# A change to a kernel

A Trainium2 kernel in raw Bass. Each change is traced through the code before it is run; then its result is given, and at the end why.

## The inputs

From the reference program:

~~~python
D_MODEL = 1024
BATCH = 1
SEQ = 256
DEPTH = 2
N_MIXERS = 2
N_POOL_LAYERS = (DEPTH + 1) // 2
N_ATTN_LAYERS = DEPTH // 2
POOL_WINDOWS = (2, 4, 8, 16)
N_POOL_GROUPS = len(POOL_WINDOWS)
POOL_GROUP_DIM = D_MODEL // N_POOL_GROUPS
HEAD_DIM = 64
N_Q_HEADS = D_MODEL // HEAD_DIM
N_KV_HEADS = 4
GQA_GROUP = N_Q_HEADS // N_KV_HEADS
WINDOW = 128
BLOCK = 128
ROPE_THETA = 500000.0
ROT_DIM = HEAD_DIM // 4
D_FF = 2816
LN_EPS = 1e-5
DEEPNORM_ALPHA = (2 * DEPTH) ** 0.25
DEEPNORM_BETA = (8 * DEPTH) ** -0.25
NEG_INF = -1e30
kernel_name = "hybrid_pool_swa_sink_macaron_deepnorm"
_drawn_inputs = setup_inputs
def setup_inputs(seed: int = 0) -> dict:
    key = jax.random.key(seed)
    ks = jax.random.split(key, 16)
    f32 = jnp.float32
    D, F = D_MODEL, D_FF
    QKV = (N_Q_HEADS + 2 * N_KV_HEADS) * HEAD_DIM
    x = jax.random.normal(ks[0], (BATCH, SEQ, D), f32)
    offs = jax.random.randint(ks[1], (BATCH, 1), 0, 1024, dtype=jnp.int32)
    positions = jnp.arange(SEQ, dtype=jnp.int32)[None, :] + offs
    ln_g = 1.0 + 0.02 * jax.random.normal(ks[2], (DEPTH, 3, D), f32)
    ln_b = 0.02 * jax.random.normal(ks[3], (DEPTH, 3, D), f32)
    ffn_w_gate = jax.random.normal(ks[4], (DEPTH, 2, D, F), f32) * D ** -0.5
    ffn_w_up = jax.random.normal(ks[5], (DEPTH, 2, D, F), f32) * D ** -0.5
    ffn_w_down = jax.random.normal(ks[6], (DEPTH, 2, F, D), f32) * (F ** -0.5 * DEEPNORM_BETA)
    pool_w = jax.random.normal(ks[7], (N_POOL_LAYERS, N_POOL_GROUPS, POOL_GROUP_DIM, POOL_GROUP_DIM), f32) * (POOL_GROUP_DIM ** -0.5 * DEEPNORM_BETA)
    pool_b = 0.01 * jax.random.normal(ks[8], (N_POOL_LAYERS, D), f32)
    pool_scale = 1.0 + 0.1 * jax.random.normal(ks[9], (N_POOL_LAYERS, D), f32)
    attn_w_qkv = jax.random.normal(ks[10], (N_ATTN_LAYERS, D, QKV), f32) * D ** -0.5
    attn_b_qkv = 0.01 * jax.random.normal(ks[11], (N_ATTN_LAYERS, QKV), f32)
    attn_sinks = 0.5 * jax.random.normal(ks[12], (N_ATTN_LAYERS, N_Q_HEADS), f32)
    attn_w_o = jax.random.normal(ks[13], (N_ATTN_LAYERS, N_Q_HEADS * HEAD_DIM, D), f32) * ((N_Q_HEADS * HEAD_DIM) ** -0.5 * DEEPNORM_BETA)
    attn_b_o = 0.01 * jax.random.normal(ks[14], (N_ATTN_LAYERS, D), f32)
    return {"x": x, "positions": positions, "ln_g": ln_g, "ln_b": ln_b,
            "ffn_w_gate": ffn_w_gate, "ffn_w_up": ffn_w_up, "ffn_w_down": ffn_w_down,
            "pool_w": pool_w, "pool_b": pool_b, "pool_scale": pool_scale,
            "attn_w_qkv": attn_w_qkv, "attn_b_qkv": attn_b_qkv, "attn_sinks": attn_sinks,
            "attn_w_o": attn_w_o, "attn_b_o": attn_b_o}
def setup_inputs(seed=0):
    import zlib
    import numpy as np
    out = dict(_drawn_inputs(seed))
    spreads = {}
    factors = {'pool_b': 8.0, 'attn_b_qkv': 8.0, 'attn_sinks': 8.0, 'attn_b_o': 8.0}
    for name, (base, spread) in spreads.items():
        noise = np.random.default_rng([zlib.crc32(name.encode()), seed]).standard_normal(out[name].shape)
        drawn = base * np.exp(spread * noise) if base else spread * noise
        out[name] = __import__('jax').numpy.asarray(drawn.astype(out[name].dtype))
    for name, factor in factors.items():
        out[name] = (out[name] * factor).astype(out[name].dtype)
    return out
~~~

## The kernel

This version passes the check below. Parts that the changes do not touch are left out, as marked.

~~~python
import math
from contextlib import ExitStack
import numpy as np
import concourse.bass as bass
from concourse import mybir
P = 128
D = 1024
S = 256
F = 2816
KT = D // P
TT = S // P
UNITS = F // P
FFNS = 4
HD = 64
NQ = 16
NKV = 4
ROT = 16
HALF = ROT // 2
THETA = 500000.0
WINDOWS = (2, 4, 8, 16)
GC = D // len(WINDOWS)
ALPHA = 4.0 ** 0.25
EPS = 1e-5
SCALE = HD ** -0.5
NEG = -1e30
LAST = 3
QKV_UNITS = 6
POOL_UNITS = 2
WO_UNITS = 8
RAW_UNITS = 1
FIRST = 2
WIDE = UNITS - 3
G0 = [0, UNITS, 2 * UNITS, 3 * UNITS + QKV_UNITS]
D0 = [0, UNITS + POOL_UNITS, 2 * UNITS + POOL_UNITS, 3 * UNITS + POOL_UNITS + WO_UNITS]
G_QKV = 3 * UNITS
D_POOL = UNITS
D_WO = 3 * UNITS + POOL_UNITS
X0 = [g - RAW_UNITS for g in G0]
X_QKV = G_QKV - RAW_UNITS
EXTRA = 2
G_SLOTS = 3
D_SLOTS = 4
T_EVENT = {1: 1, 2: 2, 3: 3, 4: 4}
SQUARED = {1: 1, 2: 1, 3: 1, 4: 1, 5: 0}
FFN_NORM = [0, 2, 3, 5]
FFN_EVENT = [0, 1, 2, 4]
QKV_EVENT = 3
def trunk_kernel(nc, x, positions, ln_g, ln_b, w_gate, w_up, w_down, pool_w, pool_b, pool_scale,
# ... lines 49 to 52 left out
    ALU = mybir.AluOpType
    ACT = mybir.ActivationFunctionType
    AX = mybir.AxisListType
    with ExitStack() as ctx:
        def sb(name, shape, dt=f32):
            return ctx.enter_context(nc.sbuf_tensor(name, shape, dt))
        def sem(name):
            return ctx.enter_context(nc.semaphore(name))
# ... lines 61 to 67 left out
        xT_hi, xT_lo = xT[:, :, 0, :], xT[:, :, 1, :]
# ... lines 69 to 105 left out
        ps = ctx.enter_context(nc.psum_tensor("ps", [P, 8, 512], f32))
        ACC = [[ps[:, 2 * t + h, :] for h in range(2)] for t in range(TT)]
        WORK = 4
# ... lines 109 to 170 left out
        pT_ps = sem("pT_ps")
        pT_a = sem("pT_a")
        pT_v = sem("pT_v")
        oT_ps = sem("oT_ps")
        oT_hi_done = sem("oT_hi_done")
        oT_lo_done = sem("oT_lo_done")
        y_done = sem("y_done")
        out_done = sem("out_done")
        WO_AT = ((), (), (2, 3), (), (4, 5), (6,), (7,), ())
        K_PARTS, K_HALVES = ((0, 2), (2, 4), (4, 8)), ((0, 4), (4, 8))
        K_UP = ((0, 4), (4, 6), (6, 8))
        TASKS = [(g, n) for g in range(NKV) for n in range(TT)]
        def ln_scale(n):
            return aux[:, 0:D] if n == 1 else gb[:, 0, :]
        def ln_offset(n):
            return kx[:, 0:D] if n == 1 else aux[:, 0:D] if n == 4 else gb[:, 1, :]
        def square_count(n):
            return sum(m <= n for m in SQUARED)
        def d_count(E):
            return E - (POOL_UNITS if E > D_POOL else 0)
        def pool_raw(j):
            return raw_d[:, (D_POOL // 2) % 2, j, :]
        def after(eng, s, value):
            if not isinstance(value, int) or value > 0:
                eng.wait_ge(s, value)
        def raw_unit(G, half):
            c = raw_g[:, (G // 2) % 2, half, :].rearrange("p (k f) -> p k f", k=KT)
            return c[:, :, (G % 2) * P:(G % 2 + 1) * P]
        def raw_qkv(G, half):
            return raw_g[:, (G // 2) % 2, G % 2, half * 1024:(half + 1) * 1024].rearrange("p (k f) -> p k f", k=KT)
        def g_slot(f, u):
            if f is None:
                return (0, EXTRA, 1, 0, 1, 0)[u]
            if f > 0 and u == 1:
                return EXTRA
            return (u == 0) * (f > 1) if f > 0 and u < 2 else (u - 1) % 2 if f == 1 else u % 2
        def next_splits(f, u, it):
            if 1 <= u < UNITS - 2:
                return [(f, u + 2, it)]
            if f in (1, 2) and u == UNITS - 2:
                return [next_first(f, 0)]
            return []
        def next_first(f, u):
            return (f + 1 if f != 2 else None, u)
        def hT_bank():
            return ACC[0][0].rearrange("p (u s) -> p u s", u=2)
        def tokens_bank(t):
            return ps[:, WORK + 2 + t, :].rearrange("p (u m f) -> p u m f", u=2, m=2)
        def g_half(buf, slot, half):
            return buf[:, slot, half * 1024:(half + 1) * 1024].rearrange("p (k f) -> p k f", k=KT)
        def direct(f, u):
            return u in (0, UNITS - 1) or f > 0 and u == 1
        def split_unit(f, u):
            return (X_QKV + u, G_QKV + u, raw_qkv) if f is None else (X0[f] + u, G0[f] + u, raw_unit)
        def unit_bank(u, m):
            return ps[:, WORK + 2 * (u % 2) + m, :]
        def x_bank(e, t, q):
            return ps[:, WORK + 2 * t + q, :] if e == QKV_EVENT else ACC[t][q]
# ... lines 229 to 233 left out
        def _(sp):
# ... lines 235 to 240 left out
            def load_gate_up(f, c, it=0):
                C = G0[f] // 2 + c
                if f == 0 and c == 2:
                    sp.wait_ge(g_used, RAW_UNITS)
                if f > 0 or c >= 2:
                    sp.wait_ge(g_lo_done, 2 * (X0[f] + 2 * c - 2) + 8 * it)
                dst = raw_g[:, C % 2, :, :].rearrange("p m (k f) -> p m k f", k=KT)
                for m, w in enumerate((gate_v, up_v)):
                    sp.dma_start(dst[:, m], w[f, :, :, bass.ds(2 * P * c + 4 * P * it, 2 * P)]).then_inc(g_in[C % 2], 16)
            def load_down(f, c, it=0):
                E = D0[f] // 2 + c
                after(sp, d_lo_done, d_count(2 * (E - 1)) + 4 * it)
                if E == D_POOL // 2 + 2:
                    sp.wait_ge(acc_done, 8)
                for m in range(2):
                    sp.dma_start(raw_d[:, E % 2, m, :], down_v[f, :, bass.ds(2 * c + m + 4 * it, 1), :].rearrange("p a d -> p (a d)")).then_inc(d_in[E % 2], 16)
            def load_d(E, srcs):
                after(sp, d_lo_done, d_count(2 * (E - 1)))
                for m, src in enumerate(srcs):
                    dst = raw_d[:, E % 2, m, :]
                    sp.dma_start(dst.rearrange("p (g d) -> p g d", g=4) if len(src.shape) == 3 else dst, src).then_inc(d_in[E % 2], 16)
            def load_first(m, k0, k1, s):
                dst = raw_g[:, 0, m, :].rearrange("p (k f) -> p k f", k=KT)
                sp.dma_start(dst[:, k0:k1, :], (gate_v, up_v)[m][0, :, k0:k1, 0:2 * P]).then_inc(s, 16)
# ... lines 265 to 278 left out
            for f in range(FFNS):
# ... lines 280 to 292 left out
                if f == 2:
                    for i, j in enumerate((2, 0, 1)):
                        C = G_QKV // 2 + i
# ... lines 296 to 311 left out
        def _(gp):
# ... lines 313 to 320 left out
            def load_scale(n):
                gp.dma_start(ln_scale(n), ln_g[n // 3, n % 3:n % 3 + 1, :].to_broadcast([P, D])).then_inc(scale_in, 16)
            def load_offset(n):
                gp.dma_start(ln_offset(n), ln_b[n // 3, n % 3:n % 3 + 1, :].to_broadcast([P, D])).then_inc(offset_in, 16)
            def low_half(f, u, half):
                X, G, src = split_unit(f, u)
                gp.wait_ge(g_hi_done, 2 * X + half + 1)
                gp.wait_ge(g_lo_done, 2 * X + half)
                gp.tensor_tensor(g_half(g_lo, g_slot(f, u), half), src(G, half), g_half(g_hi, g_slot(f, u), half).bitcast(f32),
                                 ALU.subtract).then_inc(g_lo_done, 1)
            def attention_pool():
                gp.dma_start(gb[:, 0, :], b_o[0:1, :].to_broadcast([P, D])).then_inc(b_o_in, 16)
                sink(0)
                sink(1)
                gp.wait_ge(res_done, 2)
                load_scale(4)
                for i in range(2, len(TASKS)):
                    if i == 4:
                        gp.wait_ge(qkv_sb, 6)
                        load_offset(4)
                    sink(i)
                low_half(3, 1, 1)
            def sink(i):
                g = TASKS[i][0]
                if i == 0:
                    gp.wait_ge(small_in, 32)
                    gp.wait_ge(h_lo_done, 3 * UNITS)
                elif i > 1:
                    gp.wait_ge(e_done, i - 1)
                gp.tensor_copy(sc[i % 2][:, :, P].rearrange("p (e a) -> p e a", e=2),
                               sinkb[:, 4 * g:4 * g + 4].rearrange("p (a e) -> p e a", e=2)).then_inc(sink_in, 1)
# ... lines 352 to 376 left out
                    gp.dma_start(aux[:, 0:1536], b_qkv[0:1, :].to_broadcast([P, 1536])).then_inc(aux_in, 16)
                elif n == 4:
                    attention_pool()
                for t in range(TT):
                    if n == 0:
                        if t == 1:
                            gp.wait_ge(xn_done, 2)
                        low_half(1, 1, t)
                    elif t == 0 and n in (2, 3):
                        low_half(*next_first(n - 1, 1), 1)
                    gp.wait_ge(stat_done, 2 * n + t + 1)
                    gp.tensor_tensor(rstd[:, t, 1:2], rstd[:, t, 0:1], mhalf[:, :], ALU.pow).then_inc(rstd_done, 1)
        def attention_act(act, g_split, d_split):
            def wo_split(k):
                d_split(D_WO + k)
            def duplicate(t):
                act.wait_ge(qkv_sb, t + 1)
                act.activation(kd[:, t, :, 1, :], kd[:, t, :, 0, :], ACT.Copy).then_inc(dup_done, 1)
            def transposed(c, t):
                act.wait_ge(qkT_ps, 2 * c + t + 1)
                bank = ps[:, (2 if c == 2 else WORK + 2) + t, :].rearrange("p (a s) -> p a s", a=4)
                if c == 0:
                    act.activation(kT[:, :, t * P:(t + 1) * P], bank, ACT.Copy).then_inc(qkT_done, 1)
                else:
                    act.activation(qT[:, 4 * c - 4:4 * c, t * P:(t + 1) * P], bank, ACT.Copy, scale=SCALE).then_inc(qkT_done, 1)
            def diag(i):
                g, n = TASKS[i]
                if n == 1:
                    act.wait_ge(s_done, i + 1)
                    after(act, pT_ps, i - 1)
                    act.activation(sc[i % 2][:, :, 0:P], two_banks[:, :, P:2 * P], ACT.Copy).then_inc(diag_done, 1)
            def exps(i):
                act.wait_ge(m_done, i + 1)
                for h in range(4):
                    ins = act.activation(sc[i % 2][:, h, :], sc[i % 2][:, h, :], ACT.Exp, bias=sm[:, i % 2, 1, h:h + 1],
                                         accum_out=sm[:, i % 2, 3, h:h + 1])
                ins.then_inc(e_done, 1)
            def pT_copy(i):
                if TASKS[i][1] == 0:
                    act.wait_ge(pT_ps, i + 1)
                    act.activation(pT0[:, :, :], ps[:, WORK + 2, :].rearrange("p (h q) -> p h q", h=4), ACT.Copy).then_inc(pT_a, 1)
            def o_hi(i):
                g, n = TASKS[i]
                act.wait_ge(oT_ps, i + 1)
                act.activation(xT_hi[:, 2 * g:2 * g + 2, n * P:(n + 1) * P], ps[:, WORK + 3, 0:2 * P].rearrange("p (a q) -> p a q", a=2),
                               ACT.Copy).then_inc(oT_hi_done, 1)
            g_split(None, 2)
            duplicate(0)
            g_split(None, 3)
            duplicate(1)
            wo_split(0)
            wo_split(1)
            g_split(None, 4)
            transposed(0, 0)
            transposed(0, 1)
            transposed(1, 0)
            g_split(None, 5)
            act.activation(sm[:, 0, 5, 0:1], mhalf[:, :], ACT.Exp)
            transposed(1, 1)
            exps(0)
            diag(1)
            for i in range(len(TASKS)):
                if i >= 1:
                    o_hi(i - 1)
                if i in (0, 2, 6):
                    pT_copy(i)
                if i == 2:
                    transposed(2, 1)
                if i + 1 < len(TASKS):
                    exps(i + 1)
                if i == 4:
                    pT_copy(i)
                if i + 2 < len(TASKS):
                    diag(i + 2)
                if i == 1:
# ... lines 452 to 456 left out
            g_split(3, 1)
            o_hi(len(TASKS) - 1)
            act.activation(sm[:, 0, 5, 0:1], mhalf[:, :], ACT.Silu)
        @block.scalar
        def _(act):
            def g_split(f, u, it=0, halves=(0, 1)):
                X, G, src = split_unit(f, u)
                if halves[0] == 0:
                    if f == 0 and u == 1:
                        for s in gate_in[0:3]:
                            act.wait_ge(s, 16)
                    elif f == 0 and u == 2:
                        act.wait_ge(gate_in[3], 16)
                    else:
                        act.wait_ge(g_in[(G // 2) % 2], 32 * (G // 4 + 1) + 32 * it)
                    if f is None:
                        after(act, g_used, G_QKV + (-1, -2, 0, 1, 3, 4)[u])
                    elif f == 0:
                        after(act, g_used, 0 if u < 3 else G - 1 + 4 * it)
                    else:
                        after(act, g_used, G0[f] + ((-1, -2, 0, 2) if f == 2 else (-1, 0, 0, 2))[u] if u < 4 else G - 1 + 4 * it)
                for half in halves:
                    if f == 0 and u in (1, 2) and half == 1:
                        if u == 1:
                            act.wait_ge(up_low_in, 16)
                        act.wait_ge(g_in[u - 1], 32)
                    act.activation(g_half(g_hi, g_slot(f, u), half), src(G, half), ACT.Copy).then_inc(g_hi_done, 1)
            def d_split(E, it=0):
                if E == 0:
                    act.wait_ge(unit0_in[0], 16)
                else:
                    act.wait_ge(d_in[(E // 2) % 2], 32 * (E // 4 + 1) + 32 * it)
                after(act, d_used, E - D_SLOTS + 1 + 4 * it)
                act.activation(d_hi[:, E % D_SLOTS, :], raw_d[:, (E // 2) % 2, E % 2, :], ACT.Copy).then_inc(d_hi_done, 1)
            def silu_of(f, u, it=0):
                if direct(f, u):
                    act.wait_ge(g_used, G0[f] + u + 1)
                    gate = unit_bank(u, 0)[:, 0:S]
                else:
                    act.wait_ge(gu_done, WIDE * f + u + 4 * it)
                    gate = gu[:, u % 2, 0, :]
                act.activation(gu[:, u % 2, 0, :], gate, ACT.Silu).then_inc(silu_done, 1)
            def low_of(f, u, it=0):
                act.wait_ge(g_used, G0[f] + u + 1 + 4 * it)
                both = ps[:, WORK + 2 * (u % 2):WORK + 2 * (u % 2) + 2, :]
                act.activation(gu[:, u % 2, :, :], both[:, :, S:2 * S], ACT.Copy).then_inc(low_done, 1)
            def h_hi_of(f, u, it=0):
                act.wait_ge(hf_done, UNITS * f + u + 1 + 4 * it)
                act.activation(hT_hi[:, (D0[f] + u) % D_SLOTS, :], hf[:, u % 2, :], ACT.Copy).then_inc(h_hi_done, 1)
            def unit(f, u, it=0):
                ahead = next_splits(f, u, it)
# ... lines 508 to 533 left out
            def silu_tokens(f, t):
                act.wait_ge(*((tokens_done, f) if t == 0 else (g_used, G0[f] + 2)))
                act.activation(gu[:, t, 0, :].rearrange("p (u f) -> p u f", u=2), tokens_bank(t)[:, :, 0, :], ACT.Silu).then_inc(silu_done, 1)
            def first_units(f):
                d_split(D0[f])
                d_split(D0[f] + 1)
                silu_tokens(f, 1)
                g_split(f, 3, halves=(0,))
                act.wait_ge(hT_ps, 2 * f)
                slot = D0[f] % D_SLOTS
                act.activation(hT_hi[:, slot:slot + 2, :], hT_bank(), ACT.Copy).then_inc(h_hi_done, 2)
                g_split(f, 3, halves=(1,))
                d_split(D0[f] + 2)
            def squares(n):
                t = SQUARED[n]
                act.wait_ge(mean_done, square_count(n))
                act.activation(squares_out, xn[:, t, :], ACT.Square, bias=mv[:, t, 1:2], scale=1.0 / 32,
                               accum_out=rstd[:, t, 0:1]).then_inc(var_done, 1)
            def channel_major(e, between=None):
                if e == 0:
                    for t in range(TT):
                        act.wait_ge(tr_done, 2 * t + 2)
                        act.activation(xf[:, t, 4:8, :], x_bank(0, t, 1).rearrange("p (k s) -> p k s", k=4), ACT.Copy).then_inc(xf_up_done, 1)
                for t in range(TT):
                    for q in range(2):
# ... lines 559 to 561 left out
                        act.activation(xT_hi[:, 4 * q:4 * q + 4, t * P:(t + 1) * P], x_bank(e, t, q).rearrange("p (k s) -> p k s", k=4),
                                       ACT.Copy).then_inc(x_hi_done, 1)
                    if t == 0 and between:
                        between()
            def enter(f):
                def between():
                    g_split(f, FIRST, halves=(0,))
                    squares(FFN_EVENT[f])
                    g_split(f, FIRST, halves=(1,))
                channel_major(FFN_EVENT[f], between)
                silu_tokens(f, 0)
# ... lines 573 to 576 left out
            for f in range(FFNS):
# ... lines 578 to 593 left out
                if f == 0:
                    act.wait_ge(d_scaled, POOL_UNITS)
                    for t in range(TT):
                        for c in range(2):
                            act.wait_ge(u_done, 2 * t + c + 1)
                            act.activation(uT[t][:, 4 * c:4 * c + 4, :], ps[:, WORK + 2 * t + c, :].rearrange("p (k s) -> p k s", k=4),
                                           ACT.Copy).then_inc(u_sb, 1)
                    enter(1)
                if f == 1:
# ... lines 603 to 609 left out
        def rotary_tables(dve, link):
# ... lines 611 to 618 left out
            A = [ang[:, i] for i in range(8)]
# ... lines 620 to 637 left out
        def attention_dve(dve, link, g_split, d_split, residual_bias):
            def rotate(v, tmp_a, tmp_b, heads, t):
                cos, sin, nsin = (rot[:, t, c, :].rearrange("p (a j) -> p a j", a=1).to_broadcast([P, heads, HALF]) for c in range(3))
                lo, hi = v[:, :, 0:HALF], v[:, :, HALF:ROT]
                dve.tensor_tensor(tmp_a[:, :, 0:HALF], lo, cos, ALU.mult)
                dve.tensor_tensor(tmp_a[:, :, HALF:ROT], hi, cos, ALU.mult)
                dve.tensor_tensor(tmp_b[:, :, 0:HALF], hi, nsin, ALU.mult)
                link(dve.tensor_tensor(tmp_b[:, :, HALF:ROT], lo, sin, ALU.mult))
                return dve.tensor_tensor(v[:, :, 0:ROT], tmp_a, tmp_b, ALU.add)
            def chunk(c, t):
# ... lines 648 to 654 left out
                else:
                    lo = 512 * (c - 1)
                    flat, heads = q_sb[:, t, :], 8
                    v = flat.rearrange("p (h d) -> p h d", h=8)
                    if c == 2:
                        dve.wait_ge(qkT_ps, 2 + t + 1)
                    link(dve.tensor_tensor(flat, src, aux[:, lo:lo + 512], ALU.add))
                after(dve, qkv_sb, 2 * c + t)
                tmp = rtmp[:, :, 0:heads, :]
                rotate(v, tmp[:, 0], tmp[:, 1], heads, t).then_inc(qkv_sb, 1)
            def scores(i):
                g, n = TASKS[i]
                s = sc[i % 2]
                if n == 0:
                    dve.wait_ge(s_done, i + 1)
                    after(dve, pT_ps, i - 1)
                    ins = dve.tensor_tensor(s[:, :, 0:P], two_banks[:, :, 0:P], cst[:, 1:2, :].to_broadcast([P, 4, P]), ALU.add)
                else:
                    dve.wait_ge(diag_done, g + 1)
                    ins = dve.copy_predicated(s[:, :, 0:P], cst[:, 2:3, :].bitcast(i32).to_broadcast([P, 4, P]), two_banks[:, :, 0:P])
                ins.then_inc(s_sb, 1)
            def maxima(i):
                s = sc[i % 2]
                dve.wait_ge(s_sb, i + 1)
                dve.wait_ge(sink_in, i + 1)
                dve.tensor_reduce(sm[:, i % 2, 1, :], s[:, :, :], axis=AX.X, op=ALU.max, negate=True).then_inc(m_done, 1)
            def probabilities(i):
                st = sm[:, i % 2]
                dve.wait_ge(e_done, i + 1)
                link(dve.reciprocal(st[:, 0, :], st[:, 3, :]))
                dve.tensor_tensor(sc[i % 2][:, :, 0:P], sc[i % 2][:, :, 0:P], st[:, 0, :].rearrange("p (h a) -> p h a", a=1).to_broadcast([P, 4, P]), ALU.mult).then_inc(p_done, 1)
            def pT_masked(i):
                if TASKS[i][1] == 1:
                    dve.wait_ge(pT_ps, i + 1)
                    src = ps[:, WORK + 2, :].rearrange("p (h q) -> p h q", h=4)
                    dve.tensor_tensor(pT1[:, 1], src, cst[:, 3:4, :].to_broadcast([P, 4, P]), ALU.mult)
                    dve.tensor_tensor(pT1[:, 0], src, prevT[:, :, :].to_broadcast([P, 4, P]), ALU.mult).then_inc(pT_v, 1)
            def o_lo(i):
                g, n = TASKS[i]
                dve.wait_ge(oT_hi_done, i + 1)
                at = slice(2 * g, 2 * g + 2), slice(n * P, (n + 1) * P)
                dve.tensor_tensor(xT_lo[:, at[0], at[1]], ps[:, WORK + 3, 0:2 * P].rearrange("p (a q) -> p a q", a=2),
                                  xT_hi[:, at[0], at[1]].bitcast(f32), ALU.subtract).then_inc(oT_lo_done, 1)
            dve.wait_ge(sin_done, 1)
            link(dve.tensor_scalar(rot[:, :, 2, :], rot[:, :, 1, :], -1.0, None, ALU.mult))
            dve.wait_ge(aux_in, 48)
            dve.wait_ge(cst_in, 16)
            dve.wait_ge(x_lo_done, 4 * QKV_EVENT + 4)
            link(dve.tensor_scalar(prevT[:, 0, :], cst[:, 3, :], -1.0, 1.0, ALU.mult, ALU.add))
            chunk(0, 0)
            g_split(None, 2)
            chunk(0, 1)
            g_split(None, 3)
            d_split(D_WO)
            d_split(D_WO + 1)
            g_split(None, 4)
            dve.wait_ge(b_o_in, 16)
            chunk(1, 0)
            residual_bias(0, gb[:, 0, :])
            chunk(1, 1)
            g_split(None, 5, halves=(0,))
            scores(0)
            maxima(0)
            g_split(None, 5, halves=(1,))
            probabilities(0)
            scores(1)
            maxima(1)
            residual_bias(1, gb[:, 0, :])
            for i in range(len(TASKS)):
                if i >= 1:
                    o_lo(i - 1)
                if i == 6:
                    g_split(3, 0, halves=(1,))
                pT_masked(i)
                if TASKS[i][1] == 0:
                    if i + 2 < len(TASKS):
                        scores(i + 2)
                        maxima(i + 2)
                    probabilities(i + 1)
                    if i == 0:
                        chunk(2, 0)
                elif i == 1:
# ... lines 737 to 739 left out
                    maxima(3)
                elif i + 2 < len(TASKS):
                    probabilities(i + 1)
                    scores(i + 2)
                    maxima(i + 2)
                for k in WO_AT[i]:
                    d_split(D_WO + k)
                if i == 3:
                    g_split(3, 0, halves=(0,))
            g_split(3, 1, halves=(0,))
            return lambda: o_lo(len(TASKS) - 1)
        @block.vector
        def _(dve):
            count = [0]
            def note(ins):
                count[0] += 1
                ins.then_inc(order, 1)
                return count[0]
            def link(ins):
                dve.wait_ge(order, note(ins))
            def g_split(f, u, it=0, halves=(0, 1)):
                X, G, src = split_unit(f, u)
                for half in halves:
                    dve.wait_ge(g_hi_done, 2 * X + half + 1 + 8 * it)
                    dve.tensor_tensor(g_half(g_lo, g_slot(f, u), half), src(G, half), g_half(g_hi, g_slot(f, u), half).bitcast(f32), ALU.subtract).then_inc(g_lo_done, 1)
            def d_split(E, it=0):
                dve.wait_ge(d_hi_done, d_count(E) + 1 + 4 * it)
                dve.tensor_tensor(d_lo[:, E % D_SLOTS, :], raw_d[:, (E // 2) % 2, E % 2, :], d_hi[:, E % D_SLOTS, :].bitcast(f32), ALU.subtract).then_inc(d_lo_done, 1)
            def gate_up_sum(f, u, it=0):
                dve.wait_ge(low_done, WIDE * f + u + 4 * it)
                both = ps[:, WORK + 2 * (u % 2):WORK + 2 * (u % 2) + 2, :]
                dve.tensor_tensor(gu[:, u % 2, :, :], both[:, :, 0:S], gu[:, u % 2, :, :], ALU.add).then_inc(gu_done, 1)
            def h_of(f, u, it=0):
                dve.wait_ge(silu_done, UNITS * f + u + 1 + 4 * it)
                up = unit_bank(u, 1)[:, 0:S] if direct(f, u) else gu[:, u % 2, 1, :]
                dve.tensor_tensor(hf[:, u % 2, :], gu[:, u % 2, 0, :], up, ALU.mult).then_inc(hf_done, 1)
            def h_lo_of(f, u, it=0):
                dve.wait_ge(h_hi_done, UNITS * f + u + 1 + 4 * it)
                slot = (D0[f] + u) % D_SLOTS
                dve.tensor_tensor(hT_lo[:, slot, :], hf[:, u % 2, :], hT_hi[:, slot, :].bitcast(f32), ALU.subtract).then_inc(h_lo_done, 1)
            def unit(f, u, it=0):
                ahead = next_splits(f, u, it)
# ... lines 782 to 803 left out
            def h_tokens(f, t):
                dve.wait_ge(silu_done, UNITS * f + t + 1)
                dve.tensor_tensor(hf[:, t, :].rearrange("p (u f) -> p u f", u=2), gu[:, t, 0, :].rearrange("p (u f) -> p u f", u=2),
                                  tokens_bank(t)[:, :, 1, :], ALU.mult).then_inc(hf_done, 1)
            def first_units(f):
                d_split(D0[f])
                h_tokens(f, 1)
                d_split(D0[f] + 1)
                g_split(f, 3, halves=(0,))
                dve.wait_ge(h_hi_done, UNITS * f + 2)
                slot = D0[f] % D_SLOTS
                dve.tensor_tensor(hT_lo[:, slot:slot + 2, :], hT_bank(), hT_hi[:, slot:slot + 2, :].bitcast(f32), ALU.subtract).then_inc(h_lo_done, 2)
                g_split(f, 3, halves=(1,))
                d_split(D0[f] + 2)
            def enter(f, last_low=None):
                e = FFN_EVENT[f]
                layer_norm(e, lambda: x_lo(e, 0), last_low)
                x_lo(e, 1)
                h_tokens(f, 0)
                g_split(f, FIRST)
            HALVES = [slice(512 * h, 512 * (h + 1)) for h in range(2)]
            def residual_sum(n, t, h):
                coef = (1.0 if n in (1, 4) else 0.5) / ALPHA
                dve.wait_ge(acc_done, 4 * n + 2 * t + h + 1)
                if n == 4:
                    dve.wait_ge(res_done, t + 1)
                total = {"accum_out": sums[:, h:h + 1]} if SQUARED.get(n) == t else {}
                link(dve.scalar_tensor_tensor(xn[:, t, HALVES[h]], ACC[t][h], coef, xn[:, t, HALVES[h]], ALU.mult, ALU.add, **total))
            def mean(n, t):
                for h in range(2):
                    residual_sum(n, t, h)
                dve.tensor_scalar(mv[:, t, 1:2], sums[:, 0:1], sums[:, 1:2], -1.0 / (32 * D), ALU.add, ALU.mult).then_inc(mean_done, 1)
                link(dve.tensor_scalar(mv[:, t, 0:1], sums[:, 0:1], sums[:, 1:2], 1.0 / D, ALU.add, ALU.mult))
            def squared_variance(n, t):
                dve.wait_ge(var_done, square_count(n))
                dve.tensor_scalar(rstd[:, t, 0:1], rstd[:, t, 0:1], EPS / ALPHA ** 2, None, ALU.add).then_inc(stat_done, 1)
            def half_stats(n, t, h):
                residual_sum(n, t, h)
                note(dve.bn_stats(stats[:, h, :], xn[:, t, HALVES[h]]))
            def variance(n, t, last_low=None):
                if last_low:
                    last_low()
                dve.wait_ge(order, count[0])
                link(dve.bn_aggr(mv[:, t, :], stats[:, :, :].rearrange("p a b -> p (a b)")))
                dve.tensor_scalar(rstd[:, t, 0:1], mv[:, t, 1:2], EPS / ALPHA ** 2, None, ALU.add).then_inc(stat_done, 1)
            def centre(n, t):
                if t == 0:
                    dve.wait_ge(scale_in, 16 * (n + 1))
                for h in range(2):
                    out_ = centred[:, HALVES[h]] if n == 5 and t == 0 else xn[:, t, HALVES[h]]
                    dve.scalar_tensor_tensor(out_, xn[:, t, HALVES[h]], mv[:, t, 0:1], ln_scale(n)[:, HALVES[h]],
                                             ALU.subtract, ALU.mult).then_inc(cen_done, 1)
            def scale(n, t):
                if t == 0:
                    if n == 0:
                        dve.wait_ge(bias_done, 3)
                    else:
                        dve.wait_ge(offset_in, 16 * (n + 1))
                dve.wait_ge(rstd_done, 2 * n + t + 1)
                for h in range(2):
                    dve.wait_ge(cen_done, 4 * n + 2 * t + h + 1)
                    in_ = centred[:, HALVES[h]] if n == 5 and t == 0 else xn[:, t, HALVES[h]]
                    dve.scalar_tensor_tensor(xn[:, t, HALVES[h]], in_, rstd[:, t, 1:2], ln_offset(n)[:, HALVES[h]],
                                             ALU.mult, ALU.add).then_inc(xn_done if n < 5 else y_done, 1)
# ... lines 868 to 881 left out
            def last_norm(n):
                mean(n, 0)
                centre(n, 0)
                squared_variance(n, 0)
                half_stats(n, 1, 0)
                scale(n, 0)
                half_stats(n, 1, 1)
                variance(n, 1)
                centre(n, 1)
                scale(n, 1)
            def x_lo(e, t):
                for q in range(2):
                    dve.wait_ge(x_hi_done, 4 * e + 2 * t + q + 1)
                    at = slice(4 * q, 4 * q + 4), slice(t * P, (t + 1) * P)
                    dve.tensor_tensor(xT_lo[:, at[0], at[1]], x_bank(e, t, q).rearrange("p (k s) -> p k s", k=4), xT_hi[:, at[0], at[1]].bitcast(f32),
                                      ALU.subtract).then_inc(x_lo_done, 1)
            def residual_bias(t, bias):
                dve.scalar_tensor_tensor(xn[:, t, :], bias, 1.0 / ALPHA, xn[:, t, :], ALU.mult, ALU.add).then_inc(res_done, 1)
# ... lines 900 to 934 left out
        def pool_maps(pe, t, groups):
            if t == 0:
                pe.wait_ge(d_scaled, POOL_UNITS)
            for g in groups:
                if g % 2 == 0:
                    pe.wait_ge(u_sb, 2 * t + g // 2 + 1)
                for j in range(2):
                    ins = pe.matmul(ACC[t][g // 2][:, (g % 2) * GC:(g % 2 + 1) * GC], uT[t][:, 2 * g + j, :],
                                    pool_raw(j)[:, g * GC:(g + 1) * GC], start=j == 0, stop=j == 1)
                if g % 2 == 1:
                    ins.then_inc(acc_done, 1)
        def pool_pe(pe, last_down):
            def means(t, src, columns, first, last):
                for k in range(KT):
                    if k % 4 == 0 and t == src:
                        pe.wait_ge(xn_done, 2 * t + k // 4 + 1)
                    out_ = ps[:, WORK + 2 * t + k // 4, (k % 4) * P:(k % 4 + 1) * P]
                    ins = pe.matmul(out_, xn[:, src, k * P:(k + 1) * P], band[:, k // 2, columns:columns + P],
                                    start=first and k % 4 == 0, stop=last and k % 4 == 3)
                    if t == 1 and src == 0 and k == 0:
                        ins.then_inc(d_used, 1)
                    elif last and k % 4 == 3:
                        ins.then_inc(u_done, 1)
# ... lines 958 to 965 left out
        def attention_pe(pe, three, down, transposes, last_down):
            ident = cst[:, 0, :]
            e = QKV_EVENT
            def qkv(c, half, t, used=False, part=None, d_counted=False, lows=range(4)):
                X, slot = X_QKV + 2 * c + half, g_slot(None, 2 * c + half)
                bank = ps[:, (2 * c + t) % 4, :]
                tok = slice(t * P, (t + 1) * P)
                if part != 1:
                    if c == 0:
                        pe.wait_ge(x_hi_done, 4 * e + 2 * t + half + 1)
                    if c == 2 and half == 0:
                        pe.wait_ge(qkv_sb, t + 1)
                    for j in range(4):
                        if t == 0 and j % 2 == 0:
                            pe.wait_ge(g_lo_done, 2 * X + j // 2 + 1)
                        w_hi, w_lo = (b[:, slot, 512 * j:512 * (j + 1)] for b in (g_hi, g_lo))
                        k = 4 * half + j
                        ins = pe.matmul(bank, xT_hi[:, k, tok], w_hi, start=k == 0, stop=False)
                        if j == 0 and (used or d_counted):
                            ins.then_inc(d_used if d_counted else g_used, 1)
                        pe.matmul(bank, xT_hi[:, k, tok], w_lo, start=False, stop=False)
                if part != 0:
                    if c == 0:
                        pe.wait_ge(x_lo_done, 4 * e + 2 * t + half + 1)
                    for j in lows:
                        k = 4 * half + j
                        last = pe.matmul(bank, xT_lo[:, k, tok], g_hi[:, slot, 512 * j:512 * (j + 1)], start=False, stop=k == KT - 1)
                    return last
            def to_channels(c, t, used=False):
                if c == 0:
                    pe.wait_ge(dup_done, t + 1)
                    pe.wait_ge(x_lo_done, 4 * e + 4)
                else:
                    pe.wait_ge(qkv_sb, 2 * c + t + 1)
                    if c == 1:
                        pe.wait_ge(qkT_done, t + 1)
                for j in range(4):
                    src = kd[:, t, j, :, :].rearrange("p e d -> p (e d)") if c == 0 else q_sb[:, t, P * j:P * (j + 1)]
                    last = pe.transpose(ps[:, (2 if c == 2 else WORK + 2) + t, P * j:P * (j + 1)], src, ident)
                    if j == 0 and used:
                        last.then_inc(g_used, 1)
                last.then_inc(qkT_ps, 1)
            def scores(i):
                g, n = TASKS[i]
                if i == 0:
                    pe.wait_ge(hf_done, 3 * UNITS)
                if i in (0, 1, 4, 5):
                    pe.wait_ge(qkT_done, {0: 3, 1: 4, 4: 5, 5: 6}[i])
                after(pe, s_sb, i)
                for a in range(2):
                    for e in range(2):
                        rows = slice(HD * e, HD * (e + 1))
                        last = pe.matmul(two_banks[:, 2 * e + a, 0:(n + 1) * P], qT[rows, 2 * g + a, n * P:(n + 1) * P],
                                         kT[rows, g, 0:(n + 1) * P], start=True, stop=True)
                last.then_inc(s_done, 1)
            def probs_T(i):
                if i == 0:
                    pe.wait_ge(qkT_done, 3)
                pe.wait_ge(p_done, i + 1)
                for h in range(4):
                    last = pe.transpose(ps[:, WORK + 2, P * h:P * (h + 1)], sc[i % 2][:, h, 0:P], ident)
                last.then_inc(pT_ps, 1)
            def values(i):
                g, n = TASKS[i]
                pe.wait_ge(pT_a if n == 0 else pT_v, g + 1)
                after(pe, oT_lo_done, i)
                if i == 0:
                    pe.wait_ge(qkT_done, 4)
                parts = [(vd[:, 0, g, :], pT0[:, :, :])] if n == 0 else [(vd[:, t, g, :], pT1[:, t]) for t in range(TT)]
                for j, (v, p) in enumerate(parts):
                    for e in range(2):
                        last = pe.matmul(ps[HD * e:HD * (e + 1), WORK + 3, 0:2 * P], v, p[:, 2 * e:2 * e + 2, :].rearrange("p a q -> p (a q)"),
                                         start=j == 0, stop=j == len(parts) - 1)
                        if i == 1 and j == 0 and e == 0:
                            last.then_inc(g_used, 1)
                last.then_inc(oT_ps, 1)
            def wo(k, ts=(0, 1), hs=(0, 1)):
                if ts[0] == 0:
                    pe.wait_ge(oT_lo_done, 2 * (k // 2) + (2 if ts[-1] == 1 else 1))
                    if k == 0:
                        pe.wait_ge(qkT_done, 6)
                else:
                    pe.wait_ge(oT_lo_done, 2 * (k // 2) + 2)
                down(D_WO + k, xT_hi[:, k, :], xT_lo[:, k, :], ts, k == 0, k == WO_UNITS - 1, hs=hs)
            transposes(e, 0)
            last_down(2)
            qkv(0, 0, 0, part=0, d_counted=True)
            qkv(0, 1, 0, part=0)
            qkv(0, 0, 0, part=1)
            qkv(0, 1, 0, part=1, lows=range(2))
            transposes(e, 1)
            qkv(0, 1, 0, part=1, lows=range(2, 4)).then_inc(qkv_done, 1)
            qkv(0, 0, 1).then_inc(g_used, 1)
            qkv(0, 1, 1).then_inc(qkv_done, 1)
            qkv(1, 0, 0, used=True)
            qkv(1, 0, 1).then_inc(g_used, 1)
# ... lines 1062 to 1072 left out
            probs_T(0)
            scores(2)
            qkv(2, 1, 0, part=1).then_inc(qkv_done, 1)
            values(0)
            scores(3)
            probs_T(1)
            qkv(2, 1, 1).then_inc(qkv_done, 1)
            to_channels(2, 0)
            values(1)
            scores(4)
            probs_T(2)
            to_channels(2, 1)
            values(2)
            wo(0)
            for i in range(3, len(TASKS)):
                if i + 2 < len(TASKS):
                    scores(i + 2)
                probs_T(i)
                if i < 6:
                    wo(i - 2)
                else:
                    wo(4, (i - 6,))
                if i == 7:
                    for h in range(2):
                        for k in (6, 7):
                            wo(k, (0,), hs=(h,))
                values(i)
                if i == 6:
                    wo(5, (0,))
            wo(5, (1,))
            for h in range(2):
                for k in range(6, 8 - h):
                    wo(k, (1,), hs=(h,))
        @block.tensor
        def _(pe):
            ident = cst[:, 0, :]
            def three(out_, l_hi, l_lo, r_hi, r_lo, start, stop):
                pe.matmul(out_, l_hi, r_hi, start=start, stop=False)
                pe.matmul(out_, l_hi, r_lo, start=False, stop=False)
                return pe.matmul(out_, l_lo, r_hi, start=False, stop=stop)
            def raw_gate():
                for part, (k0, k1) in enumerate(K_PARTS):
                    pe.wait_ge(gate_in[part], 16)
                    if part != 1:
                        pe.wait_ge((xf_lo_done, xf_up_done)[k0 // 4], 2)
                    for k in range(k0, k1):
                        pe.matmul(unit_bank(0, 0)[:, 0:S], raw_unit(0, 0)[:, k, :], xf[:, :, k, :], start=k == 0, stop=k == KT - 1)
            def raw_up():
                pe.wait_ge(up_low_in, 16)
                for k in range(KT):
                    if k == 4:
                        pe.wait_ge(g_in[0], 32)
                    last = pe.matmul(unit_bank(0, 1)[:, 0:S], raw_unit(0, 1)[:, k, :], xf[:, :, k, :], start=k == 0, stop=k == KT - 1)
                last.then_inc(g_used, 1)
            def gate_up_tokens(f, t, part=None):
                e, first = FFN_EVENT[f], g_slot(f, 0)
                out_, tok = ps[:, WORK + 2 + t, :], slice(t * P, (t + 1) * P)
                w_hi, w_lo = (b[:, first:EXTRA + 1:EXTRA - first, :].rearrange("p u (m k f) -> p u m k f", m=2, k=KT) for b in (g_hi, g_lo))
                if t == 0 and part == 0:
                    pe.wait_ge(g_lo_done, 2 * (X0[f] + 2))
                for k in range(KT if part != 1 else 0):
                    if k % 4 == 0:
                        pe.wait_ge(x_hi_done, 4 * e + 2 * t + k // 4 + 1)
                    ins = pe.matmul(out_, xT_hi[:, k, tok], w_hi[:, :, :, k, :], start=k == 0, stop=False)
                    if f > 1 and t == 0 and k == 0:
                        ins.then_inc(d_used, 1)
# ... lines 1139 to 1147 left out
            def h_transposes(f, t):
                pe.wait_ge(hf_done, UNITS * f + t + 1)
                for u in range(2):
                    last = pe.transpose(hT_bank()[:, u, t * P:(t + 1) * P], hf[:, t, u * P:(u + 1) * P], ident)
                last.then_inc(hT_ps, 1)
            def gate_up(f, u, it=0, ms=(0, 1)):
# ... lines 1154 to 1172 left out
                if ms[-1] == 1:
                    last.then_inc(g_used, 1)
            def down(E, l_hi, l_lo, ts, first, final, it=0, hs=(0, 1)):
                if ts[0] == 0:
                    pe.wait_ge(d_lo_done, d_count(E) + 1 + 4 * it)
                for t in ts:
                    for h in hs:
                        w_hi, w_lo = (b[:, E % D_SLOTS, 512 * h:512 * (h + 1)] for b in (d_hi, d_lo))
                        tok = slice(t * P, (t + 1) * P)
                        last = three(ACC[t][h], l_hi[:, tok], l_lo[:, tok], w_hi, w_lo, first, final)
                        if final:
                            last.then_inc(acc_done, 1)
                if not final and ts[-1] == TT - 1 and hs[-1] == 1:
                    last.then_inc(d_used, 1)
            def ffn_down(f, u, ts=(0, 1), it=0, hs=(0, 1)):
                if ts[0] == 0:
                    pe.wait_ge(h_lo_done, UNITS * f + u + 1 + 4 * it)
                if u == 0:
                    pe.wait_ge(x_lo_done, 4 * FFN_EVENT[f] + 4)
                E = D0[f] + u
                final = u == UNITS - 1
                down(E, hT_hi[:, E % D_SLOTS, :], hT_lo[:, E % D_SLOTS, :], ts, u == 0, final, it, hs)
            def last_down(f):
                ffn_down(f, UNITS - 1, (1,), hs=(1,))
            def transposes(e, t, used=0):
                for q in range(2):
                    pe.wait_ge(*((xn_done, 4 * e + 2 * t + q + 1) if e > 0 else (x_in[t], 16)))
                    for k in range(4 * q, 4 * q + 4):
                        last = pe.transpose(x_bank(e, t, q)[:, (k % 4) * P:(k % 4 + 1) * P], xn[:, t, k * P:(k + 1) * P], ident)
                        if k == 0 and used:
                            last.then_inc(d_used, used)
                    last.then_inc(tr_done, 1)
# ... lines 1205 to 1259 left out
_INS = ["x", "positions", "ln_g", "ln_b", "ffn_w_gate", "ffn_w_up", "ffn_w_down", "pool_w", "pool_b", "pool_scale",
        "attn_w_qkv", "attn_b_qkv", "attn_sinks", "attn_w_o", "attn_b_o"]
def pool_bands():
    full = np.zeros((4, S, S), np.float64)
    for g, win in enumerate(WINDOWS):
        for s in range(S):
            lo = max(s + 1 - win, 0)
            full[g, lo:s + 1, s] = 1.0 / (s + 1 - lo)
            full[g, s, s] -= 1.0
    return np.concatenate([full[:, :P, :], full[:, P:, P:]], axis=2).astype(np.float32)
def attention_masks():
    q, j = np.arange(P)[:, None], np.arange(P)[None, :]
    eye = (q == j)
    return np.stack([eye, (j > q) * NEG, j > q, j >= q]).astype(np.float32)
def kernel(**inputs):
# ... lines 1275 to 1279 left out
    for name, a in named:
        a = np.ascontiguousarray(a)
        arrays[f"in_{name}"] = a
        args.append(nc.dram_tensor(f"in_{name}", a.shape, mybir.dt.from_np(a.dtype), kind="ExternalInput").ap())
    args.append(nc.dram_tensor("out_y", (1, S, D), mybir.dt.float32, kind="ExternalOutput").ap())
# ... lines 1285 to 1288 left out
~~~

## The check

Each version is built for the chip and then run in the instruction-level simulator with its race detector on. The run must end, and the outputs must be finite and agree with the reference within bounds. A version can fail by a data race, a semaphore race, a deadlock, NaN or inf, wrong values, a read of memory that it has not written, or a refusal by the build. The simulator fills memory that was never written with NaN and refuses most reads of bytes that still belong to an earlier tile.

## Change 1, to the kernel above

~~~diff
--- before.py
+++ after.py
@@ -417,8 +417,8 @@
                     act.activation(pT0[:, :, :], ps[:, WORK + 2, :].rearrange("p (h q) -> p h q", h=4), ACT.Copy).then_inc(pT_a, 1)
             def o_hi(i):
                 g, n = TASKS[i]
-                act.wait_ge(oT_ps, i + 1)
-                act.activation(xT_hi[:, 2 * g:2 * g + 2, n * P:(n + 1) * P], ps[:, WORK + 3, 0:2 * P].rearrange("p (a q) -> p a q", a=2),
+                act.wait_ge(oT_ps, i + (2 if i in (2, 4) else 1))
+                act.activation(xT_hi[:, 2 * g:2 * g + 2, n * P:(n + 1) * P], ps[:, WORK + 3, 2 * P * n:2 * P * (n + 1)].rearrange("p (a q) -> p a q", a=2),
                                ACT.Copy).then_inc(oT_hi_done, 1)
             g_split(None, 2)
             duplicate(0)
@@ -436,7 +436,9 @@
             exps(0)
             diag(1)
             for i in range(len(TASKS)):
-                if i >= 1:
+                if i >= 1 and i not in (3, 5):
+                    if i in (4, 6):
+                        o_hi(i - 2)
                     o_hi(i - 1)
                 if i in (0, 2, 6):
                     pT_copy(i)
@@ -693,7 +695,7 @@
                 g, n = TASKS[i]
                 dve.wait_ge(oT_hi_done, i + 1)
                 at = slice(2 * g, 2 * g + 2), slice(n * P, (n + 1) * P)
-                dve.tensor_tensor(xT_lo[:, at[0], at[1]], ps[:, WORK + 3, 0:2 * P].rearrange("p (a q) -> p a q", a=2),
+                dve.tensor_tensor(xT_lo[:, at[0], at[1]], ps[:, WORK + 3, 2 * P * n:2 * P * (n + 1)].rearrange("p (a q) -> p a q", a=2),
                                   xT_hi[:, at[0], at[1]].bitcast(f32), ALU.subtract).then_inc(oT_lo_done, 1)
             dve.wait_ge(sin_done, 1)
             link(dve.tensor_scalar(rot[:, :, 2, :], rot[:, :, 1, :], -1.0, None, ALU.mult))
@@ -721,7 +723,9 @@
             maxima(1)
             residual_bias(1, gb[:, 0, :])
             for i in range(len(TASKS)):
-                if i >= 1:
+                if i >= 1 and i not in (3, 5):
+                    if i in (4, 6):
+                        o_lo(i - 2)
                     o_lo(i - 1)
                 if i == 6:
                     g_split(3, 0, halves=(1,))
@@ -1022,31 +1026,31 @@
                 if i == 0:
                     pe.wait_ge(qkT_done, 3)
                 pe.wait_ge(p_done, i + 1)
+                if i in (3, 5):
+                    pe.wait_ge(pT_a, i // 2 + 1)
                 for h in range(4):
                     last = pe.transpose(ps[:, WORK + 2, P * h:P * (h + 1)], sc[i % 2][:, h, 0:P], ident)
                 last.then_inc(pT_ps, 1)
             def values(i):
                 g, n = TASKS[i]
                 pe.wait_ge(pT_a if n == 0 else pT_v, g + 1)
-                after(pe, oT_lo_done, i)
+                after(pe, oT_lo_done, i - n)
                 if i == 0:
                     pe.wait_ge(qkT_done, 4)
                 parts = [(vd[:, 0, g, :], pT0[:, :, :])] if n == 0 else [(vd[:, t, g, :], pT1[:, t]) for t in range(TT)]
                 for j, (v, p) in enumerate(parts):
                     for e in range(2):
-                        last = pe.matmul(ps[HD * e:HD * (e + 1), WORK + 3, 0:2 * P], v, p[:, 2 * e:2 * e + 2, :].rearrange("p a q -> p (a q)"),
+                        last = pe.matmul(ps[HD * e:HD * (e + 1), WORK + 3, 2 * P * n:2 * P * (n + 1)], v, p[:, 2 * e:2 * e + 2, :].rearrange("p a q -> p (a q)"),
                                          start=j == 0, stop=j == len(parts) - 1)
                         if i == 1 and j == 0 and e == 0:
                             last.then_inc(g_used, 1)
                 last.then_inc(oT_ps, 1)
             def wo(k, ts=(0, 1), hs=(0, 1)):
-                if ts[0] == 0:
-                    pe.wait_ge(oT_lo_done, 2 * (k // 2) + (2 if ts[-1] == 1 else 1))
-                    if k == 0:
+                for t in ts:
+                    if k == 0 and t == 0:
                         pe.wait_ge(qkT_done, 6)
-                else:
-                    pe.wait_ge(oT_lo_done, 2 * (k // 2) + 2)
-                down(D_WO + k, xT_hi[:, k, :], xT_lo[:, k, :], ts, k == 0, k == WO_UNITS - 1, hs=hs)
+                    pe.wait_ge(oT_lo_done, 2 * (k // 2) + t + 1)
+                    down(D_WO + k, xT_hi[:, k, :], xT_lo[:, k, :], (t,), k == 0, k == WO_UNITS - 1, hs=hs)
             transposes(e, 0)
             last_down(2)
             qkv(0, 0, 0, part=0, d_counted=True)
@@ -1082,7 +1086,6 @@
             scores(4)
             probs_T(2)
             to_channels(2, 1)
-            values(2)
             wo(0)
             for i in range(3, len(TASKS)):
                 if i + 2 < len(TASKS):
@@ -1096,7 +1099,10 @@
                     for h in range(2):
                         for k in (6, 7):
                             wo(k, (0,), hs=(h,))
-                values(i)
+                if i in (3, 5):
+                    values(i - 1)
+                if i != 4:
+                    values(i)
                 if i == 6:
                     wo(5, (0,))
             wo(5, (1,))
~~~

### Trace

1. Hunks in order.
 - `o_hi`: waits `oT_ps` for i+1, or i+2 when i is 2 or 4. It reads bank WORK+3 at columns 256n to 256n+256.
 - ACT loop: no `o_hi` at trips 3 and 5; `o_hi(i-2)` and `o_hi(i-1)` at trips 4 and 6.
 - `o_lo` and the DVE loop: the same columns, the same trips.
 - `probs_T`: new wait on `pT_a` at i = 3 and 5, before bank WORK+2 is written.
 - `values`: waits `oT_lo_done` for i-n and writes the half selected by n.
 - `wo`: waits and calls `down` per t.
 - PE order: `values(2)` moves into trip 3, `values(4)` into trip 5.

2. Extents. For n = 1, `2 * P * n:2 * P * (n + 1)` is 256:512. It ends at 512 fp32, or 2 KiB, exactly the end of one bank. Writer and both readers use the same n. Output partitions stay 0:64 and 64:128, and the operands are legal as before.

3. Accumulation bits. `values(3)` starts with `start=j == 0` in the bank that holds the result of `values(2)`. The Trainium skill (PSUM) says a start flag clears written bits over the bank and the quadrants written, and leaves the data. `values(2)` is a closed group by then (one part, start and stop), so no sum is open. `values(3)` at j = 1 adds to columns that its own j = 0 set. Each e owns two quadrants of its own. The results survive.

4. Is bank WORK+2 overwritten before its reader has finished? Its order is probs_T 0 to 7.
 - `probs_T(3)` no longer follows `values(2)`, which waited for `pT_a` 2; the new wait is 3 // 2 + 1 = 2.
 - `probs_T(5)` waits 5 // 2 + 1 = 3, the copy of task 4.
 - `probs_T(4)` and `probs_T(6)` follow `values(3)` and `values(5)`, which wait `pT_v` 2 and 3.
 - `probs_T(7)` follows `values(6)`, with `pT_a` 4.
 All eight writes are guarded.

5. pT0 has one buffer, and `values(2)` now runs later. `pT_copy(4)` waits `pT_ps` 5. That increment comes from `probs_T(4)`, issued after `values(2)` and `values(3)`, and the skill page on TensorE states that matmuls start and complete in program order. `pT_copy(6)` waits 7, after `values(4)`. For pT1, `pT_masked(5)` waits 6, after `values(3)`, and `pT_masked(7)` waits 8, after `values(5)`.

6. Can PE write one half of WORK+3 while ACT or DVE reads the other half?
 - `values(1)`: `oT_lo_done` is now 0, so only `pT_v` 1 holds it. DVE trip 1 runs `o_lo(0)` before `pT_masked(1)`, which increments `pT_v`, and the DVE queue is FIFO. `o_lo(0)` itself waits for `o_hi(0)`. Ordered.
 - `values(2)` waits 2, so both readers of pair 0 are done. `values(3)` follows on PE; `o_hi(2)` waits `oT_ps` 4, so no reader starts between them.
 - `values(4)` waits 4; `o_hi(4)` waits 6.
 - `values(6)` waits 6. `values(7)` waits `pT_v` 4, behind `o_lo(6)` at DVE trip 7.
 No PE write meets a read.

7. Can ACT and DVE read that bank together? At trip 4, `o_hi(2)` raises `oT_hi_done` to 3 and ACT goes straight on to `o_hi(3)`, whose `oT_ps` 4 is already met. DVE `o_lo(2)` starts at 3 and reads columns 0:256 while ACT reads 256:512. No line orders these two. The same holds for `o_lo(4)` and `o_hi(5)`. Both are reads of unchanging data, so no value depends on their order. The PSUM skill page nevertheless counts ScalarE-read with VectorE-read on one bank and quadrant as a collision on the chip. Whether the check's race detector counts two reads is not visible in the printed code. This stays open as a risk.

8. Deadlock walk, first moved part. PE: `probs_T(2)`, `to_channels(2,1)`, `wo(0)`. `wo(0)` needs `oT_lo_done` 1 then 2, and `qkT_done` 6. `o_hi(1)`, `pT_copy(2)` and `transposed(2, 1)` all stand at ACT trip 2 and depend on PE work already issued.
 PE trip 3: `scores(5)` needs `s_sb` 5 (DVE trip 2); `probs_T(3)` needs `p_done` 4 (DVE trip 2) and `pT_a` 2 (ACT trip 2). Then `wo(1)`, `values(2)`, `values(3)`, the last with `pT_v` 2 from DVE trip 3.

9. Middle and end.
 - PE trip 4: `scores(6)`, `probs_T(4)` with `p_done` 5, from DVE trip 3. `wo(2)` needs `oT_lo_done` 3 and 4; ACT and DVE trip 4 supply them after `oT_ps` 4.
 - PE trip 5: `probs_T(5)` needs `p_done` 6 (DVE trip 4) and `pT_a` 3 (`pT_copy(4)`, ACT trip 4). `wo(3)` needs 4. `values(4)` and `values(5)` bring `oT_ps` to 6.
 - Trip 6: `o_hi(4)` and `o_hi(5)` pass. `wo(4,(0,))` needs 5, `values(6)` needs 6, `wo(5,(0,))` needs 5.
 - Trip 7: `wo(4,(1,))` needs 6, `wo(6)` and `wo(7)` at t = 0 need 7, and the last calls need 8.
 ACT trips 3 and 5 need only scores and maxima that do not depend on the deferred `values`.

10. Weight slots. `down` with `(t,)` waits `d_lo_done` at t = 0 and increments `d_used` once, at t = 1, as the joint call did. The final unit's `acc_done` still fires per bank, in t, h order. The places of `wo_split` 2 to 7 are in left-out lines. `wo_split(6)` needs `wo(2)`, whose `oT_lo_done` 4 needed ACT trip 4 before the change too, so no earlier place is lost. `wo_split(7)` needs `wo(3)`, now issued ahead of `values(4)`.

11. xT columns. `wo(k)` for t reads the token half that `o_hi` and `o_lo` of task 2(k//2)+t wrote; the wait 2(k//2)+t+1 names exactly that task. FFN 3's token banks follow the last `wo`, behind `oT_lo_done` 8, so columns 256:512 are read by then.

12. Weighing. Values, slots, counts and progress all close. The one remaining exposure is the pair of unordered ACT and DVE reads of WORK+3 in step 7: a collision on silicon by the skill page, a fault here only if the detector counts read against read. The riskiest new write is `values(3)` beside the unread half of `values(2)`; the `oT_ps` wait of i+2 in `o_hi` closes it. The forecast is a pass, with a bank conflict as the principal alternative.

Verdict before the run: it passes the check (chance of passing: 62 in 100).

### Result

The version failed with a data race.

~~~text
PsumBankConflict: PSUM bank conflict (core 0): DVE READ(ps) and the earlier Activation READ(ps) both use PSUM bank 7, partitions 0-31, and nothing orders them: the earlier instruction is Activation instruction #471 and engine DVE is only synchronized with Activation instructions through #470.
Prior Instruction I-1173 : ACT Activation wait:S[oT_ps]>=4 out=[dt.float32r@xT_set+1152:[[4096, 128], [512, 2], [1, 128]]] in=[dt.float32@ps_set+3840:[[4096, 128], [1, 256]], 0, 1, 0] func=ActivationFunctionType.Copy  update:S[oT_hi_done]++1
Current Instruction I-2258 : DVE TensorTensor wait:S[oT_hi_done]>=3 out=[dt.float32r@xT_set+1280:[[4096, 128], [512, 2], [1, 128]]] in=[dt.float32@ps_set+3584:[[4096, 128], [1, 256]], dt.float32@xT_set+1024:[[4096, 128], [512, 2], [1, 128]]] op=AluOpType.subtract  update:S[oT_lo_done]++1
~~~

## Trying a fix

Step 7 found this fault. The earlier instruction, I-1173 (Activation #471, `oT_ps` >= 4), is `o_hi(3)`; I-2258, waiting `oT_hi_done` >= 3, is `o_lo(2)`. DVE is synchronized only through #470, `o_hi(2)`. `o_lo(2)` and `o_lo(4)` must wait for their pair's second ScalarE read.

~~~diff
--- before.py
+++ after.py
@@ -694,5 +694,5 @@
             def o_lo(i):
                 g, n = TASKS[i]
-                dve.wait_ge(oT_hi_done, i + 1)
+                dve.wait_ge(oT_hi_done, i + (2 if i in (2, 4) else 1))
                 at = slice(2 * g, 2 * g + 2), slice(n * P, (n + 1) * P)
                 dve.tensor_tensor(xT_lo[:, at[0], at[1]], ps[:, WORK + 3, 2 * P * n:2 * P * (n + 1)].rearrange("p (a q) -> p a q", a=2),
~~~

`o_lo(2)` and `o_lo(4)` now wait for 4 and 6, counts that `o_hi(3)` and `o_hi(5)` supply in the same ACT trip without needing DVE again, so no cycle arises. The next ScalarE read of bank 7 follows `values(4)` or `values(6)`, which wait for both low parts. Pairs 0 and 3 stay ordered through `pT_v`. The remaining risk is a left-out `wo_split` place or another conflict that the first stop hid. Chance of passing: 90 in 100.

The patched version passed the check.

The pass confirms that making `o_lo(2)` wait for `o_hi(3)` cures the reported conflict; the patched version was not run on a chip. The same line orders `o_lo(4)` behind `o_hi(5)`, a pair that no run tested alone. The packed halves and the deferred `values` calls stay. Given up is the overlap of the first low part with the second ScalarE read in pairs 1 and 2; pairs 0 and 3 never had it.

## Why change 1 failed

The deciding rule comes from the message and agrees with the PSUM skill page: a ScalarE and a VectorE access to one bank and quadrant must be ordered, two reads included. In the original, `after(pe, oT_lo_done, i)` held `values(3)`, and with it `o_hi(3)`, until `o_lo(2)` was done. A chip would be exposed as well (not run): the page measures such reads as a collision, mostly with wrong data for the readers.

The trace in hindsight. Step 7 found the exact pair: "No line orders these two." It then left the matter as "not visible in the printed code", leaning on "Both are reads of unchanging data, so no value depends on their order." That argument holds for an ordinary data race, but not for a PSUM bank. The skill page it cited lists reads against reads, with disjoint columns of one bank among the cases. The check's printed text names a data race without spelling out a PSUM bank conflict; the result files the `PsumBankConflict` as one.

Step 12 should therefore have ranked this above a pass.

Step 6 is right that no PE write meets a read, but it stops short of the ACT–DVE pairing. Its chains through `oT_lo_done` and `pT_v` hold on recount. The second pair in step 7, `o_lo(4)` with `o_hi(5)`, lacks an order by the same lines. The message does not name it, and the patched version orders it too.

The last sentence of step 9 is incomplete: `diag(5)` and `diag(7)`, at ACT trips 3 and 5, also wait for `pT_ps` 4 and 6. `probs_T(3)` and `probs_T(5)` supply these ahead of the deferred `values`, so its conclusion about progress holds.

To carry over. When a wait that ordered accesses to a PSUM bank is moved or relaxed, check ACT reads against DVE reads of that bank as well as reads against writes. Different columns do not separate them; different quadrants or different banks do.
